# A change to a kernel

A Trainium2 kernel in raw Bass for eight cores. Each change is traced through the code before it is run; then its result is given, and at the end why.

## The inputs

From the reference program:

~~~python
D_MODEL = 1024
BATCH = 32
SEQ = 256
DEPTH = 4
DEC_BATCH = 4
DEC_SEQ = 1024
PAST_LEN = 256
GRID_W = 64
N_HEADS = 16
HEAD_DIM = D_MODEL // N_HEADS
WIN_ROWS_MAX = 8
WIN_COLS = 16
Q_COL_BLOCK = WIN_COLS
K_COL_BLOCK = 2 * WIN_COLS
CONV_WIDTH = 31
D_FF = 4 * D_MODEL
N_MIXERS = 2
N_ATTN = (DEPTH + 1) // 2
N_CONV = DEPTH // 2
RMS_EPS = 1e-6
LN_EPS = 1e-5
kernel_name = "hybrid_natten_conformer_flow_step"
def setup_inputs(seed: int = 0) -> dict:
    key = jax.random.key(seed)
    ks = jax.random.split(key, 21)
    d = D_MODEL
    def nrm(k, shape, s):
        return jax.random.normal(k, shape, jnp.float32) * s
    return {
        "x_prompt": nrm(ks[0], (BATCH, SEQ, d), 1.0),
        "x_sample": nrm(ks[1], (DEC_BATCH, DEC_SEQ, d), 1.0),
        "cache_k": nrm(ks[2], (DEC_BATCH, N_ATTN, PAST_LEN, N_HEADS, HEAD_DIM), 1.0),
        "cache_v": nrm(ks[3], (DEC_BATCH, N_ATTN, PAST_LEN, N_HEADS, HEAD_DIM), 1.0),
        "c": nrm(ks[4], (DEC_BATCH, d), 1.0),
        "c_ctx": nrm(ks[5], (d,), 1.0),
        "norm_g": 1.0 + nrm(ks[6], (DEPTH, 2, d), 0.02),
        "w_ada": nrm(ks[7], (DEPTH, d, 6 * d), 0.5 * d ** -0.5),
        "b_ada": nrm(ks[8], (DEPTH, 6 * d), 0.01),
        "w_qkv": nrm(ks[9], (N_ATTN, d, 3 * d), d ** -0.5),
        "w_o": nrm(ks[10], (N_ATTN, d, d), d ** -0.5),
        "rpb": nrm(ks[11], (N_ATTN, N_HEADS, 2 * WIN_ROWS_MAX - 1, 2 * WIN_COLS - 1), 0.1),
        "w_pw1": nrm(ks[12], (N_CONV, d, 2 * d), d ** -0.5),
        "w_dw": nrm(ks[13], (N_CONV, CONV_WIDTH, d), CONV_WIDTH ** -0.5),
        "b_dw": nrm(ks[14], (N_CONV, d), 0.01),
        "conv_ln_g": 1.0 + nrm(ks[15], (N_CONV, d), 0.02),
        "conv_ln_b": nrm(ks[16], (N_CONV, d), 0.01),
        "w_pw2": nrm(ks[17], (N_CONV, d, d), d ** -0.5),
        "w_up": nrm(ks[18], (DEPTH, d, D_FF), d ** -0.5),
        "w_down": nrm(ks[19], (DEPTH, D_FF, d), D_FF ** -0.5),
        "final_g": 1.0 + nrm(ks[20], (d,), 0.02),
    }
~~~

## The kernel

This version passes the check below. Parts that the changes do not touch are left out, as marked.

~~~python
import contextlib
import numpy as np
import concourse.bass as bass
import concourse.mybir as mybir
from concourse.bass_utils import run_bass_kernel_spmd
F32 = mybir.dt.float32
F32R = mybir.dt.float32r
BF16 = mybir.dt.bfloat16
U8 = mybir.dt.uint8
AF = mybir.ActivationFunctionType
ALU = mybir.AluOpType
D = 1024
TOK = 1536
NT = 3
DEPTH = 4
NEG = -30000.0
SEGP = 286
def piece_plan():
    plan = []
    for l in range(DEPTH):
        for j in range(12):
            plan.append(("ada", l, j))
# ... lines 23 to 40 left out
NPIECE = len(piece_plan())
PLAN = []
def tile_kf(w, f0, nf):
    return np.ascontiguousarray(
        w[:, f0:f0 + nf].reshape(8, 128, nf).transpose(1, 0, 2)).reshape(128, 8 * nf)
def build_wall(inp):
    wall = np.empty((NPIECE, 128, 4096), np.float32)
    for n, (kind, l, j) in enumerate(PLAN):
# ... lines 49 to 73 left out
VOFF = {}
# ... lines 75 to 80 left out
NV = _nv
def fm(v):
    return np.ascontiguousarray(np.asarray(v, np.float32).reshape(8, 128).T)
def row_start(r):
    return int(np.clip(r - 4, 0, 8))
def chunk_rows(c):
    out = []
    for rq in range(16):
        rs = row_start(rq)
        if rs <= 2 * c + 1 and rs + 7 >= 2 * c:
            out.append(rq)
    return out
# ... lines 93 to 135 left out
def build_ctab(inp):
    t = np.zeros((2, 128, 1152), np.float32)
    for i in range(2):
        w = np.asarray(inp["w_dw"][i], np.float32)
        tv = t[i].reshape(4, 32, 32, 9, 4)
        for fi in range(4):
            for d in range(9):
                for fo in range(4):
                    k = 4 * (d - 4) + fi - fo + 15
                    if 0 <= k < 31:
                        tv[fi, :, :, d, fo] = w[k].reshape(32, 32).T
    return t
def build_cst():
    m = np.zeros((128, 32), np.float32)
    p = np.arange(128)
    m[p, p % 32] = 1.0
    return m
NG, NTAU, PW, NWT = 32, 384, 432, 8
SMB, SQB = 6, 7
LNB = {0: (4, 5), 1: (SMB, SQB), 2: (4, 5)}
class Plan:
    def __init__(self):
        self.todo = {"pe": [], "act": [], "dve": [], "pool": [], "sp": []}
        self.count = {}
        self.at = {}
        self.freed = [None] * 8
        self.held = set()
        self.next_bank = 0
        self.n = {}
        self.loads = 0
        self.pieces = 0
        self.place = {}
        self.late = []
        self.later = []
        self.unfinished = []
    def add(self, engine, signal, kind, key, *more, by=1):
        self.todo[engine].append((kind, key) + more)
        self.count[signal] = self.count.get(signal, 0) + by
        self.at[(kind,) + key] = (signal, self.count[signal])
        return self.at[(kind,) + key]
    def turn(self, name):
        k = self.n.get(name, 0)
        self.n[name] = k + 1
        return k
    def bank(self, lo=0, hi=8):
        for _ in range(9):
            i = self.next_bank
            if i < lo or i >= hi:
                i = lo
            self.next_bank = i + 1
            if i not in self.held:
                return i, self.freed[i]
        assert False
    def load_piece(self, place, emptied=None):
        n = self.loads
        if n < NPIECE:
            self.loads += 1
            self.place[n] = place
            self.add("pool", f"ring{place}", "load", (n,), place, emptied, by=16)
    def take_piece(self, kind, l, j):
        n = self.pieces
        self.pieces += 1
        PLAN.append((kind, l, j))
        return n
    def drop_piece(self, n):
        self.load_piece(self.place[n], ("products", self.count["products"]))
    def tick(self, rate=1):
        for it in self.late:
            it[0] -= 1
        while self.late and self.late[0][0] <= 0:
            self.late.pop(0)[1]()
        for _ in range(rate):
            if self.later:
                self.later.pop(0)[1]()
    def flush(self):
        while self.late:
            self.late.pop(0)[1]()
        while self.later:
            self.later.pop(0)[1]()
    def want_normed(self, t):
        while any(it[1] == t for it in self.unfinished):
            if any(it[0] == t for it in self.later):
                self.later.pop(0)[1]()
            else:
                self.late.pop(0)[1]()
def slot_of(t):
    return 0 if t < 2 else 1
# ... lines 223 to 236 left out
def make_plan():
    p = Plan()
    at = p.at
# ... lines 240 to 248 left out
    def ada_piece(lo=0, hi=8):
        if not ada:
            return
        l, j = ada.pop(0)
        b, freed = p.bank(lo, hi)
        n = p.take_piece("ada", l, j)
        p.add("pe", "products", "ada", (l, j), n, b, freed)
        p.drop_piece(n)
        p.freed[b] = p.add("dve", "mods", "mods", (l, j), b)
        if j in (3, 9):
            p.add("dve", "mods", "coef", (l, j // 6))
    def norm_begin(l, k, banks=(5, 6, 7)):
        p.flush()
        nid = (l, k)
        for t in range(NT):
            p.unfinished.append((nid, t))
        p.held.update(banks)
        return {"nid": nid, "banks": banks, "cnt": [0] * NT}
    def norm_chunk(ctx, c, t, source, lag=3, over=None):
        l, k = ctx["nid"]
        s = p.turn("sq")
        p.add("act", "squares", "sq", (l, k, c, t), s, source, over)
        p.n["sq_slot", s] = ("nsum", l, k, c, t)
        p.late.append([lag, lambda: norm_sum(ctx, c, t, s)])
    def norm_sum(ctx, c, t, s):
        l, k = ctx["nid"]
        b = ctx["banks"][t]
        n = ctx["cnt"][t]
        ctx["cnt"][t] += 1
        p.add("pe", "products", "nsum", (l, k, c, t), s, b, n, p.freed[b] if n == 0 else None)
        if n == 7:
            m = p.turn("rstd")
            p.add("act", "rstd", "nln", (l, k, t), b, m)
            p.add("act", "rstd", "rstd", (l, k, t), b, m)
            p.n["rstd_slot", m] = ("rstd", l, k, t)
            for cc in range(8):
                p.later.append((t, lambda cc=cc: norm_out(ctx, cc, t)))
    def norm_out(ctx, c, t):
# ... lines 287 to 289 left out
        done = p.add("dve", "norm_mul", "nmul", (l, k, c, t), b, m)
# ... lines 291 to 296 left out
            p.add("act", "normed", "normed", (l, k, c, t), m, None)
        if c == 7:
            p.freed[b] = done
            p.held.discard(b)
            p.unfinished.remove((ctx["nid"], t))
    def dense(what, l, j, fc, t, n, ready):
        b, freed = p.bank()
        p.add("pe", "products", "dense", (what, l, j, fc, t), n, b, freed, ready)
        return b
    def residual(what, l, j, fc, t, fch, g0, b, ctx, lag):
        prod = ("oprod", l, fch, t) if what == "o" else ("dense", what, l, j, fc, t)
        p.freed[b] = p.add("dve", "resid", "resid", (what, l, j // 4 if what == "down" else 0, fch, t), prod, b, g0)
        if ctx is not None:
            norm_chunk(ctx, fch, t, p.freed[b], lag)
    def mlp(l, order):
# ... lines 312 to 342 left out
        for t in range(NT):
            for j in (6, 7):
                for fc in range(2):
                    b = dense("down", l, j, fc, t, last[j - 6], at["hid", l, 7, 3, t])
                    residual("down", l, j, fc, t, (j % 4) * 2 + fc, 40, b, ctx, 2)
                    p.tick(8)
        for n in last:
            p.drop_piece(n)
    def attention_tables(l):
        i = l // 2
        ended = ("products", p.count.get("products", 0)) if l else None
        p.add("pool", "ld_tab0", "tab", (i, 0), ended, by=16)
        p.add("pool", "ld_ck", "ck", (i,), by=16)
        p.add("pool", "ld_cv", "cv", (i,), by=16)
        p.add("pool", "ld_tab1", "tab", (i, 1), None, by=16)
    def attention(l, arriving=None):
# ... lines 359 to 367 left out
        def group(kind, key, n, ready, lo, hi, evac):
            state = {}
            def part(k0, k1):
                if k0 == 0:
                    state["b"], state["freed"] = p.bank(lo, hi)
                job = (n, state["b"], state["freed"], ready, k0, k1)
                if k1 < 8:
                    p.todo["pe"].append((kind, key) + job)
                else:
                    p.add("pe", "products", kind, key, *job)
                    evac(state["b"])
            return part
        def proj(m, hp, t, lo=0, hi=8):
            def evac(b):
                prod = ("proj", i, m, hp, t)
                if m == 0:
                    p.freed[b] = p.add("dve", "q_out", "q_out", (i, hp, t), prod, b)
                else:
                    s = p.turn("stage")
                    p.freed[b] = p.add("dve", "staged", "staged", (s,), prod, b)
                    p.add("pool", "kv_cast", "k_out", (i, hp, t), s)
                    p.n["stage_slot", s] = ("k_out", i, hp, t)
                    p.add("sp", f"kv{s % 4}", "kv_store", (s,), (i, hp, t), None, by=16)
            return group("proj", (i, m, hp, t), pieces["qk", hp // 2], ("normed", l, 0), lo, hi, evac)
        def vprod(j, blk, lo=0, hi=8):
            def evac(b):
                s = p.turn("stage")
                p.freed[b] = p.add("dve", "staged", "staged", (s,), ("vprod", i, j, blk), b)
                p.add("pool", "kv_cast", "v_out", (i, j, blk), s)
                p.n["stage_slot", s] = ("v_out", i, j, blk)
                p.add("sp", f"kv{s % 4}", "kv_store", (s,), None, (i, blk, j), by=16)
            return group("vprod", (i, j, blk), pieces["v", j], ("normed", l, 0), lo, hi, evac)
        def oprod(fch, t, lo=0, hi=8, ctx=None):
            def evac(b):
                residual("o", l, fch // 4, fch % 4, t, fch, 16, b, ctx, 2)
                if ctx is None:
                    stored = [at["kv_store", p.n["stage"] - 1 - m] for m in range(4)]
                    p.add("act", "squares", "sq_early", (l, fch), at["resid", "o", l, 0, fch, t], stored)
                    at["sq", l, 1, fch, t] = at["sq_early", l, fch]
            return group("oprod", (l, fch, t), pieces["o", fch // 4], at["att_out", i, 7, 4 * t // 2 + 1], lo, hi, evac)
        def whole(part):
            part(0, 8)
            p.tick(8)
        for t in range(NT):
            p.want_normed(t)
            parts = [proj(0, 0, t), proj(1, 0, t)]
# ... lines 414 to 419 left out
                        norm_chunk(arriving, c, t + 1, at["x", t + 1], 2)
                whole(part)
        p.drop_piece(pieces["v", 0])
        p.held.update(range(6))
        def ada_now():
            if ("ada", 0) in pieces and pieces["adas"]:
                n, la, ja = pieces["adas"].pop(0)
                b, freed = p.bank(6, 8)
                p.add("pe", "products", "ada", (la, ja), n, b, freed)
                p.drop_piece(n)
                p.freed[b] = p.add("dve", "mods", "mods", (la, ja), b)
                if ja in (3, 9):
                    p.add("dve", "mods", "coef", (la, ja // 6))
# ... lines 433 to 445 left out
        def scores(k):
            st = steps[k]
            b = 2 * (k % 2)
            p.add("pe", "products", "scores", (i, k), st, b, (p.freed[b], p.freed[b + 1]))
            if st["kind"] == "own":
                st["z"] = p.turn("z")
                for e in range(len(st["ent"])):
                    p.freed[b] = p.add("dve", "biased", "biased", (i, k, e), st, b, st["z"])
        def probs(k):
            st = steps[k]
            b = 2 * (k % 2)
            if st["kind"] == "own":
                p.add("act", "probs", "probs", (i, k), st, b, st["z"])
                p.n["z_slot", st["z"]] = ("probs", i, k)
            else:
                p.freed[b] = p.add("act", "probs", "probs", (i, k), st, b, None)
            p.freed[b + 1] = p.freed[b]
        def values(k):
            st = steps[k]
            p.add("pe", "products", "pv", (i, k), st, p.freed[st["bank"]] if st["first"] else None)
        def sums(k):
            st = steps[k]
            key = (i, st["hp"], st["blk"])
            if ("recip_at", st["bank"]) in p.n:
                p.n[("recip_before",) + key] = p.n["recip_at", st["bank"]]
            p.n["recip_at", st["bank"]] = ("att_out",) + key
            p.add("act", "recip", "sumln", key, k, st)
            p.add("act", "recip", "recip", (i, st["hp"], st["blk"]), st)
        def finish(k):
            st = steps[k]
            p.freed[st["bank"]] = p.add("dve", "att_out", "att_out", (i, st["hp"], st["blk"]), st)
# ... lines 477 to 547 left out
        for fch in range(8):
            p.late.append([2, lambda fch=fch: norm_sum(ctx, fch, 2, None)])
        for t in (0, 1):
            for fch in range(8):
                oprod(fch, t, 0, 8, ctx)(0, 8)
                p.tick(8)
        for j in range(2):
            p.drop_piece(pieces["o", j])
    def conv(l):
# ... lines 557 to 564 left out
        def build_w():
            g = built[0]
            if g < NG:
                built[0] += 1
                p.add("dve", "conv_w", "conv_w", (i, g), at.get(("conv", i, (g - NWT) // 4, 3)))
        def stats(ch):
            p.add("pe", "products", "cstat", (i, ch), [p.freed[SMB], p.freed[SQB]] if ch == 0 else [])
        def conv_chunk(ch):
            for f in range(4):
                b, freed = p.bank()
                p.add("pe", "products", "conv", (i, ch, f), b, freed)
                if f == 2 and sums:
                    stats(sums.pop(0))
                p.freed[b] = p.add("act", "conv_out", "conv_out", (i, ch, f), b)
                if f == 3:
                    p.add("dve", "conv_cp", "conv_cp", (i, ch))
                    p.add("act", "conv_sq", "conv_sq", (i, ch))
            sums.append(ch)
        for j in range(4):
            n = p.take_piece("pw1", l, j)
            for t in range(NT):
                p.want_normed(t)
                for fc in (0, 2, 1, 3):
# ... lines 588 to 593 left out
                        a = gbank[fc - 2]
                        p.freed[a] = p.add("dve", "glu", "glu", (i, j, fc - 2, t), s, a)
                        p.n["sig_slot", s] = ("glu", i, j, fc - 2, t)
                    p.tick(8)
                    if (j, t) >= (1, 0) and built[0] < 8 * j:
                        build_w()
            p.held.update((SMB, SQB))
            p.drop_piece(n)
            for side in range(2):
                p.add("dve", "halo", "halo", (i, j, side))
# ... lines 604 to 612 left out
        for _ in range(4):
            build_w()
        conv_chunk(6)
        conv_chunk(7)
        stats(sums.pop(0))
        p.add("act", "ln_stat", "lnmean", (i,))
        p.freed[SMB] = at["lnmean", i]
        p.add("act", "ln_stat", "lnmsq", (i,))
        p.freed[SQB] = p.add("dve", "ln_var", "lnvar", (i,))
        p.add("act", "ln_stat", "lnln", (i,))
        p.add("act", "ln_stat", "lnrstd", (i,))
        def ln_bcast(t):
            pm, pq = LNB[t]
            p.add("pe", "products", "lnb", (i, t, 0), pm, p.freed[pm])
            p.add("pe", "products", "lnb", (i, t, 1), pq, p.freed[pq])
            p.freed[pm] = p.add("act", "ln_copy", "ln_copy", (i, t, 0), pm)
            p.freed[pq] = p.add("act", "ln_copy", "ln_copy", (i, t, 1), pq)
        def ln_chunk(t, ch):
            engine = "pool" if ch in (2, 5, 7) else "dve"
            m = p.turn("ln_" + engine)
            p.add(engine, "ln_" + engine, "lnsub", (i, t, ch), m)
            p.add(engine, "ln_" + engine, "lnmul", (i, t, ch), m)
            p.add("act", "ln_out", "ln_out", (i, t, ch), m, engine)
            p.n["ln_slot", engine, m] = ("ln_out", i, t, ch)
        ns = [p.take_piece("pw2", l, j) for j in range(2)]
        ctx = norm_begin(l, 1, banks=(7, 6, 5))
        p.held.difference_update((5, 6))
        out_bank = {}
        def product(t, fch):
            out_bank[t, fch] = dense("pw2", l, fch // 4, fch % 4, t, ns[fch // 4], None)
        def gate(t, *chunks):
            for fch in chunks:
                b = out_bank[t, fch]
                done = ("pw2k", i, 7, fch) if t == 0 and fch < 4 else ("dense", "pw2", l, fch // 4, fch % 4, t)
                p.freed[b] = p.add("dve", "resid", "resid", ("pw2", l, 0, fch, t), done, b, 16)
                norm_chunk(ctx, fch, t, p.freed[b], 99)
        def sum_two():
            for _ in range(2):
                p.late.pop(0)[1]()
        ln_bcast(0)
        for ch in range(3):
            ln_chunk(0, ch)
        ln_bcast(1)
        ln_bcast(2)
        for ch in range(3, 8):
            ln_chunk(0, ch)
        for ch in range(8):
            ln_chunk(1, ch)
# ... lines 661 to 665 left out
        for fch in (4, 5, 6):
            product(0, fch)
        gate(0, 0, 1, 2, 3)
        product(0, 7)
        gate(0, 4, 5, 6, 7)
        for ch in range(8):
            ln_chunk(2, ch)
        for fch in range(7):
            product(1, fch)
            if 1 <= fch <= 4:
                sum_two()
        gate(1, 0)
        product(1, 7)
        gate(1, 1, 2, 3, 4, 5, 6, 7)
        p.want_normed(0)
        p.held.add(6)
        for fch in range(6):
# ... lines 683 to 691 left out
        for c, it in enumerate(p.late):
# ... lines 693 to 722 left out
class Waits:
    def __init__(self, engine, sems):
        self.engine, self.sems, self.seen = engine, sems, {}
    def wait_ge(self, name, value):
        if self.seen.get(name, 0) < value:
            self.seen[name] = value
            self.engine.wait_ge(self.sems[name], value)
def build_program():
    nc = bass.Bass("TRN2", target_bir_lowering=False)
    xT_d = nc.dram_tensor("xT", [D, TOK], F32, kind="ExternalInput").ap()
    wall_d = nc.dram_tensor("wall", [NPIECE, 128, 4096], F32, kind="ExternalInput").ap()
    vec_d = nc.dram_tensor("vecs", [128, NV], F32, kind="ExternalInput").ap()
    tab_d = nc.dram_tensor("tabs", [2, 8, 128, 2944], F32, kind="ExternalInput").ap()
    ckT_d = nc.dram_tensor("ckT", [2, D, 256], F32, kind="ExternalInput").ap()
    cv_d = nc.dram_tensor("cv", [2, 256, D], F32, kind="ExternalInput").ap()
    ct_d = nc.dram_tensor("ctab", [2, 128, 1152], F32, kind="ExternalInput").ap()
    cs_d = nc.dram_tensor("cst", [128, 32], F32, kind="ExternalInput").ap()
    yT_d = nc.dram_tensor("yT", [D, TOK], F32, kind="ExternalOutput").ap()
    kT_d = nc.dram_tensor("kTo", [2, D, TOK], F32, kind="ExternalOutput").ap()
    vo_d = nc.dram_tensor("vo", [2, TOK, D], F32, kind="ExternalOutput").ap()
    xT = nc.alloc_sbuf_tensor("xTs", [128, 8, TOK], F32)
    hT = nc.alloc_sbuf_tensor("hTs", [128, 8, TOK], BF16)
    vecs = nc.alloc_sbuf_tensor("vecs_s", [128, NV], F32)
    mods = [nc.alloc_sbuf_tensor(f"mod{n}", [128, 48, 2], F32) for n in range(2)]
    coefs = [nc.alloc_sbuf_tensor(f"coef{n}", [128, 2, 8, 2], F32) for n in range(2)]
    scond = nc.alloc_sbuf_tensor("scond", [128, 8, 2], BF16)
    cst = nc.alloc_sbuf_tensor("cst_s", [128, 32], BF16)
    wr = nc.alloc_sbuf_tensor("wr", [128, 1152], BF16)
    ones_b = nc.alloc_sbuf_tensor("onesb", [128, 128], BF16)
    sel = nc.alloc_sbuf_tensor("sel", [128, 128], F32)
    ring = [nc.alloc_sbuf_tensor(f"ring{i}", [128, 4096], BF16) for i in range(3)]
    big = nc.alloc_sbuf_tensor("big", [128, 77824], U8)
    scr = nc.alloc_sbuf_tensor("scr", [128, 30208], U8)
    psum = nc.alloc_psum_tensor("ps", [128, 4096], F32)
    ps = [psum[:, 512 * i:512 * i + 512] for i in range(8)]
    def cut(region, off, nbytes, dtype):
        return region[:, off:off + nbytes].bitcast(dtype)
    def V(name, n=1, j=0):
        o = VOFF[name] + j
        return vecs[:, o:o + n]
    def xs(c, t):
        return xT[:, c, t * 512:(t + 1) * 512]
    sq = [cut(scr, 1024 * n, 1024, BF16) for n in range(6)]
    nrstd = [cut(scr, 6144 + 2048 * n, 2048, F32) for n in range(2)]
    ntmp = [cut(scr, 10240 + 2048 * n, 2048, F32) for n in range(3)]
    nstg = [cut(scr, 16384 + 2048 * n, 2048, F32) for n in range(4)]
    hid = cut(big, 0, 16 * TOK * 2, BF16).rearrange("p (c t) -> p c t", c=16)
# ... lines 770 to 775 left out
    sq_early = [cut(big, 61440 + 1024 * n, 1024, BF16) for n in range(8)]
# ... lines 777 to 790 left out
    lnt = {"dve": [cut(big, tail + 2048 * n, 2048, F32) for n in range(2)],
           "pool": [cut(big, tail + 4096 + 2048 * n, 2048, F32) for n in range(2)]}
    lmean = cut(big, tail + 8192, 2048, F32)
    lrstd = cut(big, tail + 10240, 2048, F32)
    lcp = [cut(big, tail + 12288 + 2048 * n, 2048, F32) for n in range(6)]
    plan = make_plan()
    at, slot, place = plan.at, plan.n, plan.place
    n96 = 32 * NT
    def tensor_program(e, sems):
        w = Waits(e, sems)
        for job in plan.todo["pe"]:
            kind, key = job[0], job[1]
            if kind == "dense":
# ... lines 804 to 817 left out
                for kc in range(nk):
                    ins = e.matmul(ps[b], lhsT=wv[:, kc, fc * fw:(fc + 1) * fw],
                                   rhs=src[:, kc, t * 512:(t + 1) * 512],
                                   start=(kc == 0), stop=(kc == nk - 1))
                ins.then_inc(sems["products"], 1)
            elif kind == "ada":
                n, b, freed = job[2:]
# ... lines 825 to 828 left out
                for fc in range(4):
                    for kc in range(8):
                        ins = e.matmul(ps[b][:, fc * 2:fc * 2 + 2],
                                       lhsT=ring[place[n]][:, kc * 512 + fc * 128:kc * 512 + fc * 128 + 128],
                                       rhs=scond[:, kc, :], start=(kc == 0), stop=(kc == 7))
                ins.then_inc(sems["products"], 1)
            elif kind == "nsum":
                s, b, n, freed = job[2:]
                w.wait_ge(*at[("sq",) + key])
                w.wait_ge(*at["sel",])
                if freed:
                    w.wait_ge(*freed)
                squares = sq[s % 6] if s is not None else sq_early[key[2]]
                e.matmul(ps[b], lhsT=ones_b[:, :], rhs=squares[:, :],
                         start=(n == 0), stop=(n == 7)).then_inc(sems["products"], 1)
            elif kind in ("proj", "vprod", "oprod"):
                n, b, freed, ready, k0, k1 = job[2:]
# ... lines 846 to 868 left out
                if k1 == 8:
                    ins.then_inc(sems["products"], 1)
            elif kind == "scores":
                i, _ = key
# ... lines 873 to 902 left out
                ins.then_inc(sems["products"], 1)
            elif kind == "pv":
# ... lines 905 to 913 left out
                for ent in st["ent"]:
# ... lines 915 to 930 left out
                    for par in range(2):
                        ins = e.matmul(ps[b][64 * par:64 * par + 64, 256 + c0:256 + c0 + n],
                                       lhsT=ones_b[:, 0:64], rhs=pt[:, par, o:o + n], start=False, stop=True,
                                       skip_group_check=True)
                ins.then_inc(sems["products"], 1)
            elif kind == "conv":
                i, ch, f = key
# ... lines 938 to 945 left out
                for d in ds:
                    for q in range(4):
                        o = (d * 4 + f) * 32
                        ins = e.matmul(ps[b][32 * q:32 * q + 32, 0:NTAU],
                                       lhsT=wt[(4 * ch + q) % NWT][:, o:o + 32],
                                       rhs=s4[:, 4 * cl + q, :, d:d + 64],
                                       start=(d == ds[0]), stop=(d == ds[-1]))
                ins.then_inc(sems["products"], 1)
            elif kind == "cstat":
                i, ch = key
# ... lines 956 to 960 left out
                for half, b in ((0, SMB), (1, SQB)):
                    src = sqc[:, half * 1536:(half + 1) * 1536]
                    for t in range(NT):
                        ins = e.matmul(ps[b][32 * t:32 * t + 32, :], lhsT=ones_b[:, 0:32],
                                       rhs=src[:, t * 512:(t + 1) * 512],
                                       start=(ch == 0), stop=(ch == 7), skip_group_check=True)
                ins.then_inc(sems["products"], 1)
            elif kind == "lnb":
                i, t, which = key
                b, freed = job[2:]
                w.wait_ge(*at["lnrstd", i])
                if freed:
                    w.wait_ge(*freed)
                src = lrstd if which else lmean
                e.matmul(ps[b], lhsT=sel[32 * t:32 * t + 32, :], rhs=src[32 * t:32 * t + 32, :],
                         start=True, stop=True).then_inc(sems["products"], 1)
            elif kind == "pw2k":
                i, kc, fch = key
# ... lines 979 to 983 left out
                e.matmul(ps[fch][:, :], lhsT=ring[place[n]][:, kc * 512 + fch * 128:kc * 512 + fch * 128 + 128],
                         rhs=hT[:, kc, 0:512], start=(kc == 0), stop=(kc == 7)).then_inc(sems["products"], 1)
            else:
                assert False, kind
    def scalar_program(e, sems):
        w = Waits(e, sems)
        for job in plan.todo["act"]:
            kind, key = job[0], job[1]
            if kind == "cond":
                w.wait_ge(*at["vecs",])
                e.activation(out=scond[:, :, :].rearrange("p c s -> p (c s)"), in_=V("cond", 16),
                             func=AF.Silu).then_inc(sems["cond"], 1)
            elif kind == "sq":
                l, k, c, t = key
                s, source, over = job[2:]
                w.wait_ge(*source)
                if over:
                    w.wait_ge(*over)
                if ("sq_slot", s - 6) in slot:
                    w.wait_ge(*at[slot["sq_slot", s - 6]])
                e.activation(out=sq[s % 6][:, :], in_=xs(c, t), func=AF.Square).then_inc(sems["squares"], 1)
            elif kind == "sq_early":
                l, c = key
                source, stored = job[2:]
                w.wait_ge(*source)
                for store in stored:
                    w.wait_ge(*store)
                e.activation(out=sq_early[c][:, :], in_=xs(c, 2), func=AF.Square).then_inc(sems["squares"], 1)
            elif kind == "nln":
                l, k, t = key
                b, m = job[2:]
                w.wait_ge(*at["vecs",])
                w.wait_ge(*at["nsum", l, k, 7, t])
                if ("rstd_slot", m - 2) in slot:
                    w.wait_ge(*at[slot["rstd_slot", m - 2]])
                e.activation(out=nrstd[m % 2][:, :], in_=ps[b], func=AF.Ln, bias=V("epsr"),
                             scale=1.0 / D).then_inc(sems["rstd"], 1)
# ... lines 1021 to 1042 left out
            elif kind == "relu":
# ... lines 1044 to 1046 left out
                if ("relu_slot", u - 3) in slot:
                    w.wait_ge(*at[slot["relu_slot", u - 3]])
                e.activation(out=relu_t[u % 3][:, :], in_=ps[b], func=AF.Relu).then_inc(sems["relu"], 1)
            elif kind == "probs":
                i, k = key
# ... lines 1052 to 1056 left out
                if z is not None:
                    w.wait_ge(*at["biased", i, k, len(st["ent"]) - 1])
                    e.activation(out=pT[k % 4][:, :, 0:n], in_=zb[z % 2][:, :, 0:n],
                                 func=AF.Exp).then_inc(sems["probs"], 1)
                else:
                    w.wait_ge(*at["scores", i, k])
# ... lines 1063 to 1066 left out
                    else:
                        e.activation(out=pT[k % 4][:, :, :], in_=two, func=AF.Exp).then_inc(sems["probs"], 1)
            elif kind == "sumln":
                i, hp, blk = key
# ... lines 1071 to 1073 left out
                if ("recip_before",) + key in slot:
                    w.wait_ge(*at[slot[("recip_before",) + key]])
                e.activation(out=rcp[st["bank"] % 2][:, :], in_=ps[st["bank"]][:, 256:512],
                             func=AF.Ln).then_inc(sems["recip"], 1)
            elif kind == "recip":
                st = job[2]
# ... lines 1080 to 1082 left out
            elif kind == "sig":
# ... lines 1084 to 1087 left out
                if ("sig_slot", s - 2) in slot:
                    w.wait_ge(*at[slot["sig_slot", s - 2]])
                e.activation(out=sgt[s % 2][:, :], in_=ps[b], func=AF.Sigmoid).then_inc(sems["sig"], 1)
            elif kind == "conv_out":
                i, ch, f = key
                b = job[2]
                w.wait_ge(*at["conv", i, ch, f])
                e.activation(out=vv[:, ch, f::4], in_=ps[b][:, 0:NTAU], func=AF.Identity,
                             bias=V("bdw", 1, i * 8 + ch)).then_inc(sems["conv_out"], 1)
            elif kind == "conv_sq":
                i, ch = key
                w.wait_ge(*at["conv_out", i, ch, 3])
                if ch:
                    w.wait_ge(*at["cstat", i, ch - 1])
                e.activation(out=sqc[:, 1536:3072], in_=vv[:, ch, :], func=AF.Square).then_inc(sems["conv_sq"], 1)
            elif kind == "lnmean":
                w.wait_ge(*at["cstat", key[0], 7])
                e.activation(out=lmean[0:n96, :], in_=ps[SMB][0:n96, :], func=AF.Copy,
                             scale=1.0 / D).then_inc(sems["ln_stat"], 1)
            elif kind == "lnmsq":
                w.wait_ge(*at["lnmean", key[0]])
                e.activation(out=lnt["dve"][0][0:n96, :], in_=lmean[0:n96, :],
                             func=AF.Square).then_inc(sems["ln_stat"], 1)
            elif kind == "lnln":
                w.wait_ge(*at["lnvar", key[0]])
                e.activation(out=lrstd[0:n96, :], in_=lrstd[0:n96, :], func=AF.Ln,
                             bias=V("epsl")[0:n96]).then_inc(sems["ln_stat"], 1)
            elif kind == "lnrstd":
                w.wait_ge(*at["lnln", key[0]])
                e.activation(out=lrstd[0:n96, :], in_=lrstd[0:n96, :], func=AF.Exp,
                             scale=-0.5).then_inc(sems["ln_stat"], 1)
            elif kind == "ln_copy":
                i, t, which = key
                w.wait_ge(*at["lnb", i, t, which])
                e.activation(out=lcp[2 * t + which][:, :], in_=ps[job[2]][:, :],
                             func=AF.Copy).then_inc(sems["ln_copy"], 1)
            elif kind == "ln_out":
                i, t, ch = key
                m, engine = job[2:]
                w.wait_ge(*at["lnmul", i, t, ch])
                e.activation(out=hT[:, ch, t * 512:(t + 1) * 512], in_=lnt[engine][m % 2][:, :], func=AF.Silu,
                             scale=V("lng", 1, i * 8 + ch),
                             bias=V("lnb", 1, i * 8 + ch)).then_inc(sems["ln_out"], 1)
            else:
                assert False, kind
    def vector_program(e, sems):
        w = Waits(e, sems)
        for job in plan.todo["dve"]:
            kind, key = job[0], job[1]
            if kind == "q_out":
# ... lines 1138 to 1140 left out
                e.tensor_scalar(out=qb[hp % 2][:, t * 512:(t + 1) * 512], in0=ps[b], scalar1=0.125, scalar2=None,
                                op0=ALU.mult).then_inc(sems["q_out"], 1)
            elif kind == "mods":
                l, j = key
# ... lines 1145 to 1153 left out
            elif kind == "coef":
                l, k = key
                w.wait_ge(*at["mods", l, 3 + 6 * k])
                e.scalar_tensor_tensor(
                    out=coefs[l % 2][:, k, :, :], in0=mods[l % 2][:, 8 + 24 * k:16 + 24 * k, :], scalar=1.0,
                    in1=V("ng", 8, (l * 2 + k) * 8).unsqueeze(2).to_broadcast([128, 8, 2]),
                    op0=ALU.add, op1=ALU.mult).then_inc(sems["mods"], 1)
            elif kind == "nmul":
                l, k, c, t = key
# ... lines 1163 to 1211 left out
            elif kind == "att_out":
# ... lines 1213 to 1215 left out
                e.tensor_tensor(out=oT[:, hp, blk * 256:(blk + 1) * 256], in0=ps[st["bank"]][:, 0:256],
                                in1=rcp[st["bank"] % 2][:, :], op=ALU.mult).then_inc(sems["att_out"], 1)
            elif kind == "glu":
                i, j, cl, t = key
# ... lines 1220 to 1225 left out
                e.tensor_tensor(out=uv[:, cl, :, 2 * t:2 * t + 2, 4:68],
                                in0=ps[a][:, :].rearrange("p (s w f) -> p f s w", s=2, f=4),
                                in1=sgt[s % 2][:, :].rearrange("p (s w f) -> p f s w", s=2, f=4),
                                op=ALU.mult).then_inc(sems["glu"], 1)
            elif kind == "halo":
                i, j, side = key
# ... lines 1232 to 1235 left out
                e.tensor_scalar(out=out, in0=in0, scalar1=V("flag"), scalar2=None,
                                op0=ALU.mult).then_inc(sems["halo"], 1)
            elif kind == "conv_w":
                i, g = key
# ... lines 1240 to 1245 left out
                e.tensor_tensor(out=wt[g % NWT][:, :].rearrange("p (j c) -> p j c", j=36),
                                in0=cst[:, :].unsqueeze(1).to_broadcast([128, 36, 32]),
                                in1=wr[:, g * 36:(g + 1) * 36].unsqueeze(2).to_broadcast([128, 36, 32]),
                                op=ALU.mult).then_inc(sems["conv_w"], 1)
            elif kind == "conv_cp":
                i, ch = key
                w.wait_ge(*at["conv_out", i, ch, 3])
                if ch:
                    w.wait_ge(*at["cstat", i, ch - 1])
                e.tensor_copy(out=sqc[:, 0:1536], in_=vv[:, ch, :]).then_inc(sems["conv_cp"], 1)
            elif kind == "lnvar":
                w.wait_ge(*at["lnmsq", key[0]])
                e.scalar_tensor_tensor(out=lrstd[0:n96, :], in0=ps[SQB][0:n96, :], scalar=1.0 / D,
                                       in1=lnt["dve"][0][0:n96, :], op0=ALU.mult,
                                       op1=ALU.subtract).then_inc(sems["ln_var"], 1)
            elif kind == "lnsub":
                i, t, ch = key
                m = job[2]
                w.wait_ge(*at["ln_copy", i, t, 1])
                if ("ln_slot", "dve", m - 2) in slot:
                    w.wait_ge(*at[slot["ln_slot", "dve", m - 2]])
                e.tensor_tensor(out=lnt["dve"][m % 2][:, :], in0=vv[:, ch, t * 512:(t + 1) * 512],
                                in1=lcp[2 * t][:, :], op=ALU.subtract).then_inc(sems["ln_dve"], 1)
            elif kind == "lnmul":
                m = job[2]
                w.wait_ge(*at[("lnsub",) + key])
                e.tensor_tensor(out=lnt["dve"][m % 2][:, :], in0=lnt["dve"][m % 2][:, :],
                                in1=lcp[2 * key[1] + 1][:, :], op=ALU.mult).then_inc(sems["ln_dve"], 1)
            else:
                assert False, kind
    def pool_program(e, sems):
# ... lines 1277 to 1391 left out
    with contextlib.ExitStack() as st:
        sems = {name: st.enter_context(nc.semaphore(name)) for name in plan.count}
# ... lines 1394 to 1400 left out
_CACHE = {}
# ... lines 1402 to 1408 left out
    xs = inp["x_sample"].astype(np.float32, copy=False)
    roles = []
    for core in range(8):
# ... lines 1412 to 1421 left out
    for core in range(8):
# ... lines 1423 to 1444 left out
    for core in range(8):
# ... lines 1446 to 1462 left out
~~~

## The check

Each version is built for the chip and then run in the instruction-level simulator with its race detector on. The run must end, and the outputs must be finite and agree with the reference within bounds. A version can fail by a data race, a semaphore race, a deadlock, NaN or inf, wrong values, a read of memory that it has not written, or a refusal by the build. The simulator fills memory that was never written with NaN and refuses most reads of bytes that still belong to an earlier tile.

## Change 1, to the kernel above

~~~diff
--- before.py
+++ after.py
@@ -152,7 +152,7 @@
     return m
 NG, NTAU, PW, NWT = 32, 384, 432, 8
 SMB, SQB = 6, 7
-LNB = {0: (4, 5), 1: (SMB, SQB), 2: (4, 5)}
+LNB = {0: (4, 5), 1: (SMB, SQB), 2: (2, 3)}
 class Plan:
     def __init__(self):
         self.todo = {"pe": [], "act": [], "dve": [], "pool": [], "sp": []}
@@ -168,6 +168,7 @@
         self.late = []
         self.later = []
         self.unfinished = []
+        self.leaving = []
     def add(self, engine, signal, kind, key, *more, by=1):
         self.todo[engine].append((kind, key) + more)
         self.count[signal] = self.count.get(signal, 0) + by
@@ -199,7 +200,15 @@
         return n
     def drop_piece(self, n):
         self.load_piece(self.place[n], ("products", self.count["products"]))
+    def let_go(self):
+        for it in self.leaving:
+            self.held.discard(it[1])
+        del self.leaving[:]
     def tick(self, rate=1):
+        for it in self.leaving:
+            it[0] -= 1
+        while self.leaving and self.leaving[0][0] <= 0:
+            self.held.discard(self.leaving.pop(0)[1])
         for it in self.late:
             it[0] -= 1
         while self.late and self.late[0][0] <= 0:
@@ -259,6 +268,7 @@
             p.add("dve", "mods", "coef", (l, j // 6))
     def norm_begin(l, k, banks=(5, 6, 7)):
         p.flush()
+        p.let_go()
         nid = (l, k)
         for t in range(NT):
             p.unfinished.append((nid, t))
@@ -266,9 +276,10 @@
         return {"nid": nid, "banks": banks, "cnt": [0] * NT}
     def norm_chunk(ctx, c, t, source, lag=3, over=None):
         l, k = ctx["nid"]
-        s = p.turn("sq")
+        mine = l % 2 and k == 1
+        s = p.turn("sq_conv" if mine else "sq")
         p.add("act", "squares", "sq", (l, k, c, t), s, source, over)
-        p.n["sq_slot", s] = ("nsum", l, k, c, t)
+        p.n["sq_slot", mine, s] = ("nsum", l, k, c, t)
         p.late.append([lag, lambda: norm_sum(ctx, c, t, s)])
     def norm_sum(ctx, c, t, s):
         l, k = ctx["nid"]
@@ -297,7 +308,7 @@
             p.add("act", "normed", "normed", (l, k, c, t), m, None)
         if c == 7:
             p.freed[b] = done
-            p.held.discard(b)
+            p.leaving.append([5, b])
             p.unfinished.remove((ctx["nid"], t))
     def dense(what, l, j, fc, t, n, ready):
         b, freed = p.bank()
@@ -345,7 +356,7 @@
                 for fc in range(2):
                     b = dense("down", l, j, fc, t, last[j - 6], at["hid", l, 7, 3, t])
                     residual("down", l, j, fc, t, (j % 4) * 2 + fc, 40, b, ctx, 2)
-                    p.tick(8)
+                    p.tick(3)
         for n in last:
             p.drop_piece(n)
     def attention_tables(l):
@@ -407,7 +418,7 @@
             return group("oprod", (l, fch, t), pieces["o", fch // 4], at["att_out", i, 7, 4 * t // 2 + 1], lo, hi, evac)
         def whole(part):
             part(0, 8)
-            p.tick(8)
+            p.tick(2)
         for t in range(NT):
             p.want_normed(t)
             parts = [proj(0, 0, t), proj(1, 0, t)]
@@ -420,6 +431,7 @@
                         norm_chunk(arriving, c, t + 1, at["x", t + 1], 2)
                 whole(part)
         p.drop_piece(pieces["v", 0])
+        p.let_go()
         p.held.update(range(6))
         def ada_now():
             if ("ada", 0) in pieces and pieces["adas"]:
@@ -550,7 +562,7 @@
         for t in (0, 1):
             for fch in range(8):
                 oprod(fch, t, 0, 8, ctx)(0, 8)
-                p.tick(8)
+                p.tick(2)
         for j in range(2):
             p.drop_piece(pieces["o", j])
     def conv(l):
@@ -594,9 +606,10 @@
                         a = gbank[fc - 2]
                         p.freed[a] = p.add("dve", "glu", "glu", (i, j, fc - 2, t), s, a)
                         p.n["sig_slot", s] = ("glu", i, j, fc - 2, t)
-                    p.tick(8)
+                    p.tick(2)
                     if (j, t) >= (1, 0) and built[0] < 8 * j:
                         build_w()
+            p.let_go()
             p.held.update((SMB, SQB))
             p.drop_piece(n)
             for side in range(2):
@@ -613,25 +626,29 @@
         for _ in range(4):
             build_w()
         conv_chunk(6)
+        p.add("act", "warm", "warm", (i, 0))
         conv_chunk(7)
         stats(sums.pop(0))
         p.add("act", "ln_stat", "lnmean", (i,))
         p.freed[SMB] = at["lnmean", i]
         p.add("act", "ln_stat", "lnmsq", (i,))
         p.freed[SQB] = p.add("dve", "ln_var", "lnvar", (i,))
+        def ln_bcast(t, which):
+            b = LNB[t][which]
+            p.add("pe", "products", "lnb", (i, t, which), b, p.freed[b])
+            p.add("act", "ln_copy", "ln_copy", (i, t, which), b)
+        ln_bcast(0, 0)
         p.add("act", "ln_stat", "lnln", (i,))
         p.add("act", "ln_stat", "lnrstd", (i,))
-        def ln_bcast(t):
-            pm, pq = LNB[t]
-            p.add("pe", "products", "lnb", (i, t, 0), pm, p.freed[pm])
-            p.add("pe", "products", "lnb", (i, t, 1), pq, p.freed[pq])
-            p.freed[pm] = p.add("act", "ln_copy", "ln_copy", (i, t, 0), pm)
-            p.freed[pq] = p.add("act", "ln_copy", "ln_copy", (i, t, 1), pq)
+        p.add("act", "warm", "warm", (i, 1))
         def ln_chunk(t, ch):
             engine = "pool" if ch in (2, 5, 7) else "dve"
             m = p.turn("ln_" + engine)
             p.add(engine, "ln_" + engine, "lnsub", (i, t, ch), m)
-            p.add(engine, "ln_" + engine, "lnmul", (i, t, ch), m)
+            done = p.add(engine, "ln_" + engine, "lnmul", (i, t, ch), m)
+            if engine == "dve":
+                for b in LNB[t]:
+                    p.freed[b] = done
             p.add("act", "ln_out", "ln_out", (i, t, ch), m, engine)
             p.n["ln_slot", engine, m] = ("ln_out", i, t, ch)
         ns = [p.take_piece("pw2", l, j) for j in range(2)]
@@ -649,12 +666,12 @@
         def sum_two():
             for _ in range(2):
                 p.late.pop(0)[1]()
-        ln_bcast(0)
-        for ch in range(3):
+        ln_bcast(0, 1)
+        for ch in range(4):
             ln_chunk(0, ch)
-        ln_bcast(1)
-        ln_bcast(2)
-        for ch in range(3, 8):
+        ln_bcast(1, 0)
+        ln_bcast(1, 1)
+        for ch in range(4, 8):
             ln_chunk(0, ch)
         for ch in range(8):
             ln_chunk(1, ch)
@@ -667,16 +684,21 @@
             product(0, fch)
         gate(0, 0, 1, 2, 3)
         product(0, 7)
+        p.held.update(LNB[2])
+        ln_bcast(2, 0)
+        ln_bcast(2, 1)
         gate(0, 4, 5, 6, 7)
         for ch in range(8):
             ln_chunk(2, ch)
-        for fch in range(7):
+        for fch in range(5):
             product(1, fch)
-            if 1 <= fch <= 4:
+            if fch >= 1:
                 sum_two()
-        gate(1, 0)
-        product(1, 7)
-        gate(1, 1, 2, 3, 4, 5, 6, 7)
+        gate(1, 0, 1, 2)
+        for fch in (5, 6, 7):
+            product(1, fch)
+        gate(1, 3, 4, 5, 6, 7)
+        p.held.difference_update(LNB[2])
         p.want_normed(0)
         p.held.add(6)
         for fch in range(6):
@@ -749,6 +771,7 @@
     cst = nc.alloc_sbuf_tensor("cst_s", [128, 32], BF16)
     wr = nc.alloc_sbuf_tensor("wr", [128, 1152], BF16)
     ones_b = nc.alloc_sbuf_tensor("onesb", [128, 128], BF16)
+    warm = nc.alloc_sbuf_tensor("warm", [128, 1], F32)
     sel = nc.alloc_sbuf_tensor("sel", [128, 128], F32)
     ring = [nc.alloc_sbuf_tensor(f"ring{i}", [128, 4096], BF16) for i in range(3)]
     big = nc.alloc_sbuf_tensor("big", [128, 77824], U8)
@@ -763,6 +786,7 @@
     def xs(c, t):
         return xT[:, c, t * 512:(t + 1) * 512]
     sq = [cut(scr, 1024 * n, 1024, BF16) for n in range(6)]
+    sq_conv = [cut(scr, 16384 + 1024 * n, 1024, BF16) for n in range(12)]
     nrstd = [cut(scr, 6144 + 2048 * n, 2048, F32) for n in range(2)]
     ntmp = [cut(scr, 10240 + 2048 * n, 2048, F32) for n in range(3)]
     nstg = [cut(scr, 16384 + 2048 * n, 2048, F32) for n in range(4)]
@@ -838,7 +862,10 @@
                 w.wait_ge(*at["sel",])
                 if freed:
                     w.wait_ge(*freed)
-                squares = sq[s % 6] if s is not None else sq_early[key[2]]
+                if s is None:
+                    squares = sq_early[key[2]]
+                else:
+                    squares = sq_conv[s % 12] if key[0] % 2 and key[1] == 1 else sq[s % 6]
                 e.matmul(ps[b], lhsT=ones_b[:, :], rhs=squares[:, :],
                          start=(n == 0), stop=(n == 7)).then_inc(sems["products"], 1)
             elif kind in ("proj", "vprod", "oprod"):
@@ -968,7 +995,7 @@
             elif kind == "lnb":
                 i, t, which = key
                 b, freed = job[2:]
-                w.wait_ge(*at["lnrstd", i])
+                w.wait_ge(*at["lnrstd" if which else "lnmean", i])
                 if freed:
                     w.wait_ge(*freed)
                 src = lrstd if which else lmean
@@ -999,9 +1026,12 @@
                 w.wait_ge(*source)
                 if over:
                     w.wait_ge(*over)
-                if ("sq_slot", s - 6) in slot:
-                    w.wait_ge(*at[slot["sq_slot", s - 6]])
-                e.activation(out=sq[s % 6][:, :], in_=xs(c, t), func=AF.Square).then_inc(sems["squares"], 1)
+                mine = l % 2 and k == 1
+                squares = sq_conv if mine else sq
+                if ("sq_slot", mine, s - len(squares)) in slot:
+                    w.wait_ge(*at[slot["sq_slot", mine, s - len(squares)]])
+                e.activation(out=squares[s % len(squares)][:, :], in_=xs(c, t),
+                             func=AF.Square).then_inc(sems["squares"], 1)
             elif kind == "sq_early":
                 l, c = key
                 source, stored = job[2:]
@@ -1100,13 +1130,20 @@
                 if ch:
                     w.wait_ge(*at["cstat", i, ch - 1])
                 e.activation(out=sqc[:, 1536:3072], in_=vv[:, ch, :], func=AF.Square).then_inc(sems["conv_sq"], 1)
+            elif kind == "warm":
+                i, which = key
+                w.wait_ge(*at["vecs",])
+                if 2 * i + which:
+                    w.wait_ge("warm", 2 * i + which)
+                e.activation(out=warm[:, :], in_=V("epsl"),
+                             func=AF.Silu if which else AF.Ln).then_inc(sems["warm"], 1)
             elif kind == "lnmean":
                 w.wait_ge(*at["cstat", key[0], 7])
                 e.activation(out=lmean[0:n96, :], in_=ps[SMB][0:n96, :], func=AF.Copy,
                              scale=1.0 / D).then_inc(sems["ln_stat"], 1)
             elif kind == "lnmsq":
                 w.wait_ge(*at["lnmean", key[0]])
-                e.activation(out=lnt["dve"][0][0:n96, :], in_=lmean[0:n96, :],
+                e.activation(out=lcp[5][0:n96, :], in_=lmean[0:n96, :],
                              func=AF.Square).then_inc(sems["ln_stat"], 1)
             elif kind == "lnln":
                 w.wait_ge(*at["lnvar", key[0]])
@@ -1256,21 +1293,24 @@
             elif kind == "lnvar":
                 w.wait_ge(*at["lnmsq", key[0]])
                 e.scalar_tensor_tensor(out=lrstd[0:n96, :], in0=ps[SQB][0:n96, :], scalar=1.0 / D,
-                                       in1=lnt["dve"][0][0:n96, :], op0=ALU.mult,
+                                       in1=lcp[5][0:n96, :], op0=ALU.mult,
                                        op1=ALU.subtract).then_inc(sems["ln_var"], 1)
             elif kind == "lnsub":
                 i, t, ch = key
                 m = job[2]
-                w.wait_ge(*at["ln_copy", i, t, 1])
+                pm = LNB[t][0]
+                w.wait_ge(*at["ln_copy", i, t, 0])
+                w.wait_ge(*at["conv_out", i, ch, 3])
                 if ("ln_slot", "dve", m - 2) in slot:
                     w.wait_ge(*at[slot["ln_slot", "dve", m - 2]])
                 e.tensor_tensor(out=lnt["dve"][m % 2][:, :], in0=vv[:, ch, t * 512:(t + 1) * 512],
-                                in1=lcp[2 * t][:, :], op=ALU.subtract).then_inc(sems["ln_dve"], 1)
+                                in1=ps[pm][:, :], op=ALU.subtract).then_inc(sems["ln_dve"], 1)
             elif kind == "lnmul":
                 m = job[2]
                 w.wait_ge(*at[("lnsub",) + key])
+                w.wait_ge(*at["ln_copy", key[0], key[1], 1])
                 e.tensor_tensor(out=lnt["dve"][m % 2][:, :], in0=lnt["dve"][m % 2][:, :],
-                                in1=lcp[2 * key[1] + 1][:, :], op=ALU.mult).then_inc(sems["ln_dve"], 1)
+                                in1=ps[LNB[key[1]][1]][:, :], op=ALU.mult).then_inc(sems["ln_dve"], 1)
             else:
                 assert False, kind
     def pool_program(e, sems):
~~~

### Trace

1. The hunks, in order.
   - `LNB[2]` moves from banks (4, 5) to (2, 3).
   - `leaving`, `let_go` and the start of `tick` delay the unholding of a norm bank by five ticks. `norm_begin`, `attention` and each `j` trip of `conv` call `let_go`.
   - `norm_chunk` gives layers 1 and 3, k=1, their own counter `sq_conv`, and the slot key gains `mine`.
   - `tick(8)` becomes `tick(3)` in the down loop and `tick(2)` in `whole`, oprod and pw1.
   - The tail of `conv` gains `warm` jobs, splits `ln_bcast`, and makes `freed` the DVE `lnmul`. The t=2 broadcast is issued late and products 1 are regrouped.
   - New buffers are `warm` [128,1] and `sq_conv`, 12 × 1024 B at scr 16384.
   - `lnmsq`/`lnvar` use `lcp[5]`. DVE `lnsub`/`lnmul` read PSUM.

2. `sq_conv` bytes: 16384 + 12·1024 = 28672, inside 30208. It overlies `nstg` (16384 to 24576). The other users of scr above 16384 are in left-out lines, so those aliases cannot be checked. `warm` holds 4 bytes a partition. The large regions sum to 49152+24576+77824+30208+24576+2304 = 208640, and the small tiles other than `vecs` and `warm` to 1888. `NV` is left out, so the total cannot be formed, and the growth is tiny.

3. Can a slot of `sq_conv` be rewritten before its sum? Layer 1 gives s=0..23. At s=12 the wait is on `slot["sq_slot", mine, 0]`, which is nsum t=0 c=0, and at s=23 it is on s=11. Layer 3 starts at s=24 and waits on s=12. For other norms `mine` is 0 or False, equal as dictionary keys, so the six-slot rotation keeps its waits. The PE side selects by `key[0] % 2 and key[1] == 1`, the same condition, and `s is None` is handled first. Reader and writer agree.

4. Is the conv tail's first write to `sq_conv` ordered after earlier scr readers in conv? `sq` waits on `resid`, which waits on a pw2 product, which needs `ln_out`, hence `lnmean`, hence cstat 7. PE matmuls complete in program order, so every conv matmul is over.

5. `warm`: (0,0) has no wait, (0,1) waits 1, (1,0) waits 2, (1,1) waits 3. Each job increments by 1 on ACT alone, and the semaphore exists because `sems` is built from `plan.count`. The input is `vecs`, covered by `at["vecs",]`. Ln of a positive epsilon is finite.

6. `ln_bcast(0, 0)` is issued before `lnln`. PE waits `at["lnmean", i]`, and `lmean` is then written. ACT order is lnmean, lnmsq, ln_copy(0,0), lnln, lnrstd, warm, ln_copy(0,1). lnln needs lnvar on DVE, which needs lnmsq, already ahead. No cycle.

7. `lcp[5]`: lnmsq writes and lnvar reads after `at["lnmsq"]`. The next writer is ln_copy(2,1), behind lnb(2,1), which waits lnrstd, hence lnvar. Layer 1's Pool reads of it precede `ln_out` on ACT, so layer 3's lnmsq follows them.

8. DVE PSUM reads: each of lnsub and lnmul takes exactly one PSUM input and one SBUF input, which VectorE may do; the Trainium skill allows at most one tensor input from PSUM. Do ACT and DVE meet in a bank? lnsub waits `ln_copy t,0` and reads the mean's bank. lnmul waits `ln_copy t,1` and reads the other. At t=0, ACT may copy bank 5 while DVE reads bank 4: different banks. Pool cannot read PSUM; its chunks need `lcp`, which ln_copy still fills, though its waits are in the left-out `pool_program`.

9. Does `p.freed[b] = done` cover the ACT read? `done` is an lnmul after both copies, so yes. The last DVE chunk is ch=6 (0,1,3,4,6), and its lnmul is also after all earlier lnsubs by queue order and by the lnsub waits. Between broadcasts and chunks no `p.bank()` call appears for t=0 or t=1. Bank 7 is also the norm bank for t=0. Its first nsum reads `p.freed[7]` at product(1,1), by which time it is lnmul(1,6).

10. Banks 2 and 3 for t=2. The pw2k matmuls use `ps[fch]`, fch 0..3, and gate(0,0,1,2,3) sets `freed[2]` and `freed[3]` to their residuals. Could product(0,7) sit in 2 or 3 when lnb(2) overwrites it? Products 4, 5, 6 take 4, 5, 6 if the rotation starts at 4; the lines that set this up (661 to 665) are left out. Then `next_bank` is 7, bank 7 is held, and product(0,7) takes 0. The broadcast waits the two residuals, and `held.update(LNB[2])` keeps 2 and 3 out of the rotation.

11. Continuing with 2, 3, 7 held: product(1,0..4) take 1, 4, 5, 6, 0. Their `freed` values are the residuals of (0,1), (0,4), (0,5), (0,6), (0,7), all planned by then. gate(1,0,1,2) frees 1, 4, 5, and products 5, 6, 7 take exactly 1, 4, 5. gate(1,3..7) covers 6, 0, 1, 4, 5. `sum_two` runs at fch 1..4, eight pops for the eight t=0 sums. Counts agree.

12. `want_normed(0)` now leaves bank 7 held, then 6 is added. The six t=2 products starting at `next_bank` 6 find 6 and 7 held and take 0..5 if nothing else in the loop allocates. Each was evacuated in the plan, and 2 and 3 carry lnmul(2,6). Where products 6 and 7 and their gates fall is in lines 683 to 691, left out. With 7 held there is one bank fewer than before. This is the least certain place.

13. Can a stale `leaving` entry unhold a bank held anew? `norm_begin` flushes, calls `let_go`, then holds. `attention` calls `let_go` before `range(6)`. Conv's first j trip has run `want_normed` for all t and calls `let_go` before holding 6 and 7. Each printed re-hold clears the list first. `ada_now`'s `bank(6, 8)` follows a `let_go` too, so both its banks are open.

14. Slower ticks: could nln of the third tile precede norm_out of the first on ACT? Down loop: t=0's last sum falls in trip 5, its eight norm_outs go 3, 3, 2 by trip 7, and t=1's sum comes in trip 9. Oprod: t=2's sums run in tick 2, its norm_outs end at tick 5, t=0's last sum is in tick 9 with norm_outs to tick 12, and t=1's lies beyond tick 16. In `whole` and pw1, `want_normed(t)` drains before use. The first tile's outputs are always planned in time.

15. Deadlock around t=2: PE lnb(2) waits DVE resid(0,2) and (0,3), planned before ln_chunk(2). ACT ln_copy(2,·) sits after sq(0,0..3) and before sq(0,4..7). DVE resid(0,4..7) needs only PE products ahead of lnb. No engine waits on a job behind itself.

16. Weighing: no printed line gives a certain fault. The riskiest new access is lnb(2) writing banks 2 and 3, closed by `p.freed[b]` from gate(0,0,1,2,3) and `p.held.update(LNB[2])`. What remains is the unseen t=2 allocation and scr aliases, where a race would be the likely form. The forecast is a pass.

Verdict before the run: it passes the check (chance of passing: 70 in 100).

### Result

The version passed the check. It also gave the right result on a Trainium2 chip.

## Why change 1 passed

A near version failed with a data race:

~~~text
RaceCondition: Single-core race (core 0)
WRITE(big) without proper synchronization with prior op READ(big) which is DVE instruction #621, but this WRITE is only synchronized with DVE instructions through #620.
Prior Instruction I-23078 : DVE TensorScalarPtr out=[dt.float32@big_set+14848:[[19456, 96], [1, 512]]] in=[dt.float32@ps_set+3584:[[4096, 96], [1, 512]], 0.0009765625, dt.float32@big_set+12288:[[19456, 96], [1, 512]]] op0=AluOpType.mult reverse0=False op1=AluOpType.subtract reverse1=False apply_transpose=False is_tensor_scalar_addr=False is_scalar_tensor_tensor=True is_tensor_tensor_scan=False negate_second_output=False  update:S[ln_var]++1
[cut]
~~~

From that version to this one (the hunks that bear on the fault; 3 others are left out):

~~~diff
--- before.py
+++ after.py
@@ -1143,5 +1144,5 @@
             elif kind == "lnmsq":
                 w.wait_ge(*at["lnmean", key[0]])
-                e.activation(out=lnt["dve"][0][0:n96, :], in_=lmean[0:n96, :],
+                e.activation(out=lcp[5][0:n96, :], in_=lmean[0:n96, :],
                              func=AF.Square).then_inc(sems["ln_stat"], 1)
             elif kind == "lnln":
@@ -1293,5 +1294,5 @@
                 w.wait_ge(*at["lnmsq", key[0]])
                 e.scalar_tensor_tensor(out=lrstd[0:n96, :], in0=ps[SQB][0:n96, :], scalar=1.0 / D,
-                                       in1=lnt["dve"][0][0:n96, :], op0=ALU.mult,
+                                       in1=lcp[5][0:n96, :], op0=ALU.mult,
                                        op1=ALU.subtract).then_inc(sems["ln_var"], 1)
             elif kind == "lnsub":
@@ -1299,5 +1300,5 @@
                 m = job[2]
                 pm = LNB[t][0]
-                w.wait_ge(*at["lnb", i, t, 0])
+                w.wait_ge(*at["ln_copy", i, t, 0])
                 w.wait_ge(*at["conv_out", i, ch, 3])
                 if ("ln_slot", "dve", m - 2) in slot:
~~~

The riskiest point is scratch `lnt["dve"][0]`. In the kernel before the change, `lnmsq` wrote it, `lnvar` read it, and an early DVE `lnsub` overwrote it (m = 0 in layer 1, m = 16 in layer 3). That was ordered because `lnsub` waited `at["ln_copy", i, t, 1]`, hence `lnb`, `lnrstd`, `lnln` and `lnvar`.

The near version dropped this chain: of the broadcast jobs `lnsub` waited only `at["lnb", i, t, 0]` (its `conv_out` wait does not cover `lnvar`), and `lnb` with `which` 0 waits `at["lnmean", i]`. The message names the reader, I-23078: DVE, `update:S[ln_var]`, input `big_set+12288`, in fp32 49152 bytes. Its output at 14848 is 59392 bytes, 10240 further, which matches `lrstd` at `tail + 10240`; the input is therefore `lnt["dve"][0]`. The unsynchronised writer is cut off; likely the first `lnsub` (m = 0).

The rule is the detector's: queue order alone does not order a DVE write behind an earlier DVE read of the same bytes. The VectorE page of the Trainium skill measures the kindred hazard, a DVE read after a DVE write with no semaphore between them.

At t = 0 the passing version's new wait, `at["ln_copy", i, t, 0]`, still does not follow `lnvar`, since that copy precedes `lnln` on ACT. What prevents the race is the move to `lcp[5]`: the next writer there is `ln_copy(2, 1)`, behind `lnrstd`. The new wait also keeps the ACT copy and the DVE read of one PSUM bank apart.

The trace in hindsight. Step 7 decided it for `lcp[5]`, but no step asked what lost its order when `lnsub` stopped waiting for `ln_copy` 1; step 16 ranked banks 2 and 3 riskier.

Step 13 is false: "Each printed re-hold clears the list first." Neither `p.held.update(LNB[2])` nor `p.held.add(6)` follows a `let_go`. It is harmless: the list is empty at the first, and at the second holds only bank 7.

The bank rotation in steps 10 to 12 and the tick counts in step 14 recount correctly. Step 10 rested on a start at bank 4 from left-out lines, step 12 on the unseen t=2 products, step 2 on unseen scr users and step 8 on unseen Pool waits. The pass settles these doubts for the simulator; the chip run gave the right result.

To carry over. When a DVE instruction's wait is moved to an earlier event, list every buffer that instruction writes and check that its last reader, even one just ahead on the same engine, is still ordered by a wait or an explicit drain.
